# A change to a kernel

A Trainium2 kernel in Tile. Each change is traced through the code before it is run; then its result is given, and at the end why.

## The inputs

From the reference program:

~~~python
D_MODEL = 1024
BATCH = 1
SEQ = 256
DEPTH = 1
CTX_LEN = 256
GRID_W = 64
N_RET_HEADS = 4
RET_QK_DIM = 256
RET_V_DIM = 512
RET_CHUNK = 128
N_MLA_HEADS = 8
MLA_Q_RANK = 384
MLA_KV_RANK = 256
MLA_QK_NOPE = 128
MLA_QK_ROPE = 64
MLA_V_DIM = 128
Q_BLOCK = 128
N_EXPERTS = 32
TOP_K = 4
D_FF_EXPERT = D_MODEL
SWIGLU_LIMIT = 7.0
SWIGLU_ALPHA = 1.702
MOE_BLOCK = 128
ROPE_BASE = 10000.0
EPS = 1e-6
IN_COLS = (2 * N_RET_HEADS * RET_QK_DIM + 2 * N_RET_HEADS * RET_V_DIM
           + MLA_Q_RANK + MLA_KV_RANK + MLA_QK_ROPE + 2 * D_MODEL)
kernel_name = 'hybrid_retention_mla_moe_dit_block'
~~~

The reference program's inputs, by name, type and shape:

~~~text
x: float32 [1, 256, 1024]
c: float32 [1, 1024]
ctx: float32 [1, 256, 1024]
c_ctx: float32 [1024]
norm1_g: float32 [1, 1024]
norm2_g: float32 [1, 1024]
ada_w: float32 [1, 1024, 6144]
ada_b: float32 [1, 6144]
w_in: float32 [1, 1024, 8896]
ret_decay_fwd: float32 [1, 4]
ret_decay_bwd: float32 [1, 4]
mla_q_norm_g: float32 [1, 384]
mla_w_uq: float32 [1, 384, 1536]
mla_kv_norm_g: float32 [1, 256]
mla_w_ukv: float32 [1, 256, 2048]
w_branch_ret: float32 [1, 2048, 1024]
w_branch_mla: float32 [1, 1024, 1024]
w_out: float32 [1, 1024, 1024]
router_w: float32 [1, 1024, 32]
router_b: float32 [1, 32]
exp_w_gu: float32 [1, 32, 1024, 2048]
exp_b_gu: float32 [1, 32, 2048]
exp_w_down: float32 [1, 32, 1024, 1024]
exp_b_down: float32 [1, 32, 1024]
final_norm_g: float32 [1024]
~~~

## The kernel

This version passes the check below. Parts that the changes do not touch are left out, as marked.

~~~python
import math
from contextlib import ExitStack
import numpy as np
import concourse.bass as bass
import concourse.tile as tile
from concourse import mybir
from concourse._compat import with_exitstack
F32 = mybir.dt.float32
F32R = mybir.dt.float32r
BF = mybir.dt.bfloat16
I32 = mybir.dt.int32
AF = mybir.ActivationFunctionType
OP = mybir.AluOpType
AX = mybir.AxisListType
PSUM = bass.MemoryType.PSUM
D = 1024
T = 256
TA = 512
KD = D // 128
RH = 4
MH = 8
E = 32
CAP = 64
# ... lines 24 to 32 stand in the diff
C_CQ, C_CKV = 6144, 6528
C_GR, C_GM = 6848, 7872
EPS = 1e-6
LIMIT = 7.0
ALPHA = 1.702
# ... lines 38 to 51 left out
def hybrid_block(ctx: ExitStack, tc: tile.TileContext, A, out, dbg=None):
    nc = tc.nc
    dbg = dbg or {}
    def enter(stack, name, bufs=1, **kw):
        return stack.enter_context(tc.tile_pool(name=name, bufs=bufs, **kw))
# ... lines 57 to 59 left out
    cst = enter(ctx, "cst")
    keep = enter(ctx, "keep")
    psum = enter(ctx, "psum", space=PSUM)
    order = ctx.enter_context(ExitStack())
    order.enter_context(tc.manual_schedule(engines={mybir.EngineType.PE}))
    inner = ExitStack()
    inner.enter_context(tc.manual_schedule(engines={mybir.EngineType.Activation, mybir.EngineType.DVE, mybir.EngineType.Pool,
                                             mybir.EngineType.SP}))
# ... lines 68 to 76 stand in the diff
    hps = ExitStack()
    hp = enter(hps, "hp", side="right")
    mla = ExitStack()
    mk = enter(mla, "mk")
    start = ExitStack()
    sp = enter(start, "sp")
    def wtile4():
        wr.append(wr.pop(0))
        return wr[-1].tile([128, 1024], F32, name="w4")
    crow = sp.tile([16, 128], F32, name="crow")
# ... lines 87 to 93 stand in the diff
    nc.scalar.dma_start(crow[8:16], A["c_ctx"].rearrange("(k p) -> k p", p=128))
    nc.sync.dma_start(adab, A["ada_b"].rearrange("o (r n) -> (o r) n", n=512))
    nc.gpsimd.iota(jp, pattern=[[1, 128]], base=0, channel_multiplier=-1)
    nc.gpsimd.dma_start(grow[0:8], A["norm1_g"].rearrange("o (k p) -> (o k) p", p=128))
    nc.gpsimd.dma_start(grow2, A["norm2_g"].rearrange("o (j n) -> (o j) n", n=256))
    nc.gpsimd.dma_start(grow[8:11], A["mla_q_norm_g"].rearrange("o (k p) -> (o k) p", p=128))
    nc.gpsimd.dma_start(grow[11:13], A["mla_kv_norm_g"].rearrange("o (k p) -> (o k) p", p=128))
    for i, n in enumerate(("ret_decay_fwd", "ret_decay_bwd")):
        src = A[n]
        nc.gpsimd.dma_start(dec[:, i], bass.AP(tensor=src.tensor, offset=src.offset, ap=[[0, 128], [1, RH]]))
    warm = sp.tile([128, 1], F32, name="warm")
    nc.vector.memset(warm, 0.0)
    nc.scalar.activation(warm, warm, AF.Tanh)
# ... lines 107 to 113 left out
    upper = cst.tile([128, 128], BF, name="upper")
    nc.vector.tensor_scalar(upper, jp, 0.0, None, op0=OP.is_gt)
    ones = cst.tile([128, 128], BF, name="ones")
    nc.vector.memset(ones, 1.0)
    one32 = cst.tile([128, E], F32, name="one32")
# ... lines 119 to 128 stand in the diff
    def transpose(dst, src):
        n = src.shape[0]
        nc.tensor.transpose(dst, src, ident[:n, :n])
    def rsqrt(p, ss, n, mul, name="rs_y"):
        v = p.tile([128, n], F32, name="rs_v")
# ... lines 134 to 140 left out
        nc.vector.tensor_tensor(y.bitcast(I32), magic[:, :n], b, op=OP.subtract)
        for _ in range(3):
# ... lines 143 to 147 left out
            for i in range(n):
                c = slice(i, i + 1)
                nc.vector.scalar_tensor_tensor(t[:, c], y[:, c], w[:, c], y[:, c], op0=OP.mult, op1=OP.mult)
            for i in range(n):
                c = slice(i, i + 1)
                nc.vector.scalar_tensor_tensor(y[:, c], t[:, c], 1.5, y[:, c], op0=OP.add, op1=OP.mult)
        return y
    th = sp.tile([16, 128], F32, name="cth")
    nc.scalar.activation(th, crow, AF.Tanh, scale=0.5)
    nc.vector.tensor_scalar(th, th, 0.5, 0.5, op0=OP.mult, op1=OP.add)
# ... lines 158 to 165 stand in the diff
    def pairs(row, j):
        return row.rearrange("s (j p r) -> s j r p", j=j, r=2)
    def gain_cols():
        rp = pt_()
        transpose(rp[:, 0:13], grow)
        for r in range(2):
            transpose(rp[:, 16 + 4 * r:20 + 4 * r], pairs(grow2, 1)[:, 0, r])
# ... lines 173 to 179 stand in the diff
    def step(fn, spec=None):
        steps.append((spec, fn))
    def run_steps():
        specs = [s for s, _ in steps if s]
        loads = [[]]
# ... lines 185 to 189 left out
        at = [0]
# ... lines 191 to 196 left out
        def split_to(n):
            while len(ready) <= at[0]:
                split_next()
            while len(ready) < len(loaded) and sum(len(r) == 2 for r in ready[at[0] + 1:]) < n:
                split_next()
        ahead.append(split_to)
        for spec, fn in steps:
            while len(loaded) < min(at[0] + WR, len(loads) - 1):
# ... lines 205 to 217 left out
    def load(src, r0, nk, pieces, raw=False):
        n = sum(p[1] for p in pieces)
# ... lines 220 to 233 left out
    def split(src, n):
        wp.append(wp.pop(0))
        both = wp[-1].tile([128, 2, 1024], F32R, name="ws")
        hi, lo = both[:, 0], both[:, 1]
        nc.scalar.activation(hi[:, :n], src, AF.Copy)
        nc.vector.tensor_tensor(lo[:, :n], src, hi[:, :n].bitcast(F32), op=OP.subtract)
        return hi, lo
    def split_ps(hi, lo, ps):
        nc.scalar.activation(hi, ps, AF.Copy)
        nc.vector.tensor_tensor(lo, ps, hi.bitcast(F32), op=OP.subtract)
    def mm3(ps, a, b, start, stop):
        nc.tensor.matmul(ps, a[0], b[0], start=start, stop=False, skip_group_check=True)
        nc.tensor.matmul(ps, a[0], b[1], start=False, stop=False, skip_group_check=True)
        nc.tensor.matmul(ps, a[1], b[0], start=False, stop=stop, skip_group_check=True)
    B = {}
    def bank(*names, shape=(128, 512)):
        for n in names:
            B[n] = pt_(shape)
    def ada_bias(ps, r):
        nc.tensor.matmul(ps, ident[0:12, r:r + 1].to_broadcast([12, 32]), adab, start=True, stop=False)
    def ada_half(h, ks):
        for k in ks:
            def f(w, k=k):
                if h == 0 and k == 0:
                    bank("ap0")
                ap0 = B["ap0"]
                for c in range(2):
                    g = 2 * h + c
                    if k == 0:
                        ada_bias(ap0[32 * g:32 * g + 32], 2 * c + h)
                    nc.tensor.matmul(ap0[32 * g:32 * g + 32], sT[:, k], w[:, 512 * c:512 * c + 512],
                                     start=False, stop=(k == KD - 1))
            step(f, (A["ada_w"][0], 128 * k, 1, [(512 * h, 512), (1024 + 512 * h, 512)], True))
    def ada_out(h):
        s = slice(64 * h, 64 * h + 64)
        ap0 = B["ap0"]
        nc.vector.tensor_copy(ada0[s, 0:256], ap0[s, 0:256])
        nc.scalar.activation(ada0[s, 256:512], ap0[s, 256:512], AF.Copy)
    def ada_mod(h):
        s = slice(64 * h, 64 * h + 64)
        ps = pt_((128, 4, 2, 32))
        for c in range(4):
            nc.tensor.transpose(ps[:, c].rearrange("p a b -> p (a b)"), ada0[s, 128 * c:128 * c + 128], ident[s, s])
        ks = slice(4 * h, 4 * h + 4)
# ... lines 278 to 296 stand in the diff
        ss = sp.tile([128, 4], F32, name="ss")
        for t in range(4):
            junk = sp.tile([128, D], F32, name="junk")
            nc.scalar.activation(junk, x0[:, t], AF.Square, accum_out=ss[:, t:t + 1])
        r1 = rsqrt(sp, ss, 4, 1.0 / D)
        for t in range(4):
            xt = x0[:, t]
            if t % 2:
                nc.scalar.activation(xt, xt, AF.Copy, scale=r1[:, t:t + 1])
            else:
                nc.vector.tensor_scalar(xt, xt, r1[:, t:t + 1], None, op0=OP.mult)
    def xn_transposes(u):
        for k2 in range(KD // 2):
            ps = pt_((128, 2, 256))
            for i in range(2):
                k = 2 * k2 + i
                for t in range(2):
                    transpose(ps[:, i, 128 * t:128 * t + 128], x0[:, 2 * u + t, 128 * k:128 * k + 128])
            dst = xT[:, 2 * k2:2 * k2 + 2, 256 * u:256 * u + 256]
            if k2 % 2:
                nc.scalar.activation(dst, ps, AF.Copy)
            else:
                nc.vector.tensor_copy(dst, ps)
    hh = hp.tile([128, KD, TA], F32R, name="hh")
    hl = hp.tile([128, KD, TA], F32R, name="hl")
    def modulate(u, ks):
        for k in ks:
            s = slice(256 * u, 256 * u + 256)
            hf = sp.tile([128, 256], F32, name="hf", bufs=4)
            eng = nc.gpsimd if u or k % 2 else nc.vector
            eng.tensor_scalar(hf, xT[:, k, s], mod1[:, 0, u, k:k + 1], mod1[:, 1, u, k:k + 1], op0=OP.mult, op1=OP.add)
            nc.scalar.activation(hh[:, k, s], xT[:, k, s], AF.Identity, scale=mod1[:, 0, u, k:k + 1],
                                 bias=mod1[:, 1, u, k:k + 1])
            nc.vector.tensor_tensor(hl[:, k, s], hf, hh[:, k, s].bitcast(F32), op=OP.subtract)
            if "hT" in dbg:
                nc.gpsimd.dma_start(dbg["hT"][:, k, s], hf)
    def project(pieces, jobs, kks, mid=None, at=None):
        for k2 in kks:
            def f(hi, lo, k2=k2):
                for k in range(2):
                    kk = 2 * k2 + k
                    for n, (name, cut, t, a, b, first) in enumerate(jobs):
                        if mid and at == (k, n):
                            mid()
                        s = slice(128 * t, 128 * t + 128)
                        mm3(cut(B[name]), (hh[:, kk, s], hl[:, kk, s]), (hi[:, k, a:b], lo[:, k, a:b]),
                            start=(kk == 0 and first), stop=(kk == KD - 1))
# ... lines 344 to 349 stand in the diff
        project([(c0, 512)], [(n, whole, t, 0, 512, True) for t, n in enumerate(names)], kks)
    def matmul2(names, wname, r0, c0, src, k0, first, last):
        def f(hi, lo):
            ah, al = src()
            for t in range(2):
                s = slice(128 * t, 128 * t + 128)
                for k in range(2):
                    mm3(B[names[t]], (ah[:, k0 + k, s], al[:, k0 + k, s]), (hi[:, k], lo[:, k]),
                        start=(first and k == 0), stop=(last and k == 1))
        step(f, (A[wname][0], r0, 2, [(c0, 512)]))
    PCQ = ("cq0", "cq1")
    PKV = ("kv0", "kv1", "kv2", "kv3")
    def project_cq(kks):
        project([(C_CQ, 384)], [(n, lambda p: p[:, :384], t, 0, 384, True) for t, n in enumerate(PCQ)], kks)
    def project_ckv(kks, mid=None, at=None):
        project([(C_CKV, 320)], [(n, lambda p: p[:, :320], t, 0, 320, True) for t, n in enumerate(PKV)], kks, mid, at)
    def load_rows(u, name):
        step(None, lambda: nc.sync.dma_start(x0[:, 2 * u:2 * u + 2], A[name].rearrange("o (t p) d -> p (o t) d", p=128)))
    def keep_warm(n):
        for _ in range(n):
            nc.tensor.matmul(B["spare"][:, :128], ones, ones, start=True, stop=True)
    def keep_clock(n):
        step(lambda: keep_warm(n))
    def start1():
# ... lines 374 to 381 left out
        bank(*PCQ)
        bank(*PKV)
    def start2():
        ada_mod(1)
        modulate(0, range(4, KD))
# ... lines 387 to 389 left out
        modulate(1, range(6, KD))
# ... lines 391 to 393 left out
    step(lambda: bank("spare"))
    keep_clock(CLK[0])
    step(norm_rows)
    for k in range(1, KD):
# ... lines 398 to 406 left out
    step(lambda: bank("spare"))
    for k in range(KD):
# ... lines 409 to 415 left out
    M = {}
    def open_mla():
        dump("mod1", mod1)
        nc.sync.dma_start(tabm, A["tables"][:, 1024:1536])
        for q in range(4):
            nc.sync.dma_start(bgu[32 * q:32 * q + 32], A["exp_b_gu"][0, :, 512 * q:512 * q + 512])
        start.close()
        M["mp"] = enter(mla, "mp", reuse_waits="tile")
        M["mp2"] = enter(mla, "mp2", 2, reuse_waits="tile")
        mp = M["mp"]
        M["mT"] = [p.tile([128, MH, T], F32R, name="w") for p in first]
# ... lines 427 to 439 stand in the diff
            junk = t2k([128, 512])
            nc.scalar.activation(junk[:, :384], B[PCQ[t]][:, :384], AF.Square, accum_out=sq[:, t:t + 1])
        rq = rsqrt(mp, sq, 2, 1.0 / 384)
        M["n"] = []
        for t in range(2):
            n = t2k([128, 384])
            nc.vector.tensor_scalar(n, B[PCQ[t]][:, :384], rq[:, t:t + 1], None, op0=OP.mult)
            M["n"].append(n)
    def cq_rows():
        cqh, cql = M["cq"]
        for t in range(2):
            ps = pt_((128, 3, 128))
            for k in range(3):
                transpose(ps[:, k], M["n"][t][:, 128 * k:128 * k + 128])
            f = t2k([128, 3, 128])
            nc.vector.tensor_tensor(f, ps, qgc[:, :, None].to_broadcast([128, 3, 128]), op=OP.mult)
            s = slice(128 * t, 128 * t + 128)
            split_ps(cqh[:, :, s], cql[:, :, s], f)
    def ckv_norm():
        mp = M["mp"]
        sk = mp.tile([128, 4], F32, name="sk")
        for t in range(4):
            junk = t2k([128, 512])
            nc.scalar.activation(junk[:, :256], B[PKV[t]][:, :256], AF.Square, accum_out=sk[:, t:t + 1])
        rk = rsqrt(mp, sk, 4, 1.0 / 256)
        M["n"] = []
        rows = mp.tile([128, 4, 256], F32, name="pth")
        for t in range(4):
            n = rows[:, t]
            if t % 2:
                nc.vector.tensor_scalar(n, B[PKV[t]][:, :256], rk[:, t:t + 1], None, op0=OP.mult)
            else:
                nc.scalar.activation(n, B[PKV[t]][:, :256], AF.Copy, scale=rk[:, t:t + 1])
            M["n"].append(n)
        kr = t2k([128, 4, 2, 64])
        M["kr"] = kr
        for t in range(4):
            raw = B[PKV[t]][:, 256:320]
# ... lines 478 to 489 left out
    def ckv_rows():
        ckh, ckl = M["ck"]
        for u in range(2):
            ps = pt_((128, 2, 256))
# ... lines 494 to 496 left out
            s = slice(256 * u, 256 * u + 256)
            for k in range(2):
                nc.scalar.activation(ckh[:, k, s], ps[:, k], AF.Copy, scale=kvgc[:, k:k + 1])
                nc.vector.scalar_tensor_tensor(ckl[:, k, s], ps[:, k], kvgc[:, k:k + 1], ckh[:, k, s].bitcast(F32),
                                               op0=OP.mult, op1=OP.subtract)
    def kr_rows():
        ps = pt_()
# ... lines 504 to 510 stand in the diff
    step(cq_norm)
    project_ckv(range(2, 4))
    step(cq_rows)
    project_lat(C_GM, ("gm0", "gm1"), range(0, 1))
    step(ckv_norm)
    project_lat(C_GM, ("gm0", "gm1"), range(1, 3))
    step(ckv_rows)
    project_lat(C_GM, ("gm0", "gm1"), range(3, 4))
    step(lambda: gate_mla_out(0))
    sinm5 = sinm.rearrange("p (t c h f) -> p t c h f", t=2, h=2, f=16)
    def q_up(quad, kks):
        def rotate(pair):
            pr = B["pr"][:, :, pair % 2]
            pr4 = pr.rearrange("p t (c h f) -> p t c h f", h=2, f=16)
            ta = M["mp"].tile([128, 2, 128], F32, name="ta")
            tb = M["mp"].tile([128, 2, 4, 2, 16], F32, name="tb")
# ... lines 527 to 534 left out
            M["tt", pair] = tt
        for k in kks:
            def f(hi, lo, k=k):
                if k == 0:
                    bank("pq0", "pq1", shape=(128, 2, 256))
                    bank("pr", shape=(128, 2, 2, 128))
                cqh, cql = M["cq"]
                for p in range(2):
                    for i in range(2):
                        s = slice(192 * (2 * p + i), 192 * (2 * p + i) + 128)
                        mm3(B["pq%d" % p][:, i], (hi[:, 0, s], lo[:, 0, s]), (cqh[:, k], cql[:, k]),
                            start=(i + k == 0), stop=(k == 2))
                for t in range(2):
                    s = slice(128 * t, 128 * t + 128)
                    b = [w[:, 0].rearrange("p (i n) -> p i n", i=4)[:, :, 128:192] for w in (hi, lo)]
                    mm3(B["pr"][:, t].rearrange("p a (i n) -> p (a i) n", i=2), (cqh[:, k, s], cql[:, k, s]), b,
                        start=(t + k == 0), stop=(k == 2))
                if k == 2:
                    for p in range(2):
                        pair = 2 * quad + p
                        qn = M["q", pair] = [M["mp2"].tile([128, 2, 256], F32R, name=n) for n in ("qnh", "qnl")]
                        split_ps(qn[0], qn[1], B["pq%d" % p])
                        if pair == 1:
                            M["later"] = lambda: rotate(1)
                        else:
                            rotate(pair)
            step(f, (A["mla_w_uq"][0], 128 * k, 1, [(768 * quad, 768)]))
    def q_rot(pair):
        ps = pt_((128, 4, 128))
        for c in range(4):
            transpose(ps[:, c], M["tt", pair][:, c].rearrange("p d n -> p (d n)"))
        qr = M["mp2"].tile([128, 4, 128], F32R, name="qr")
        nc.scalar.activation(qr, ps, AF.Copy)
        nc.vector.tensor_tensor(qr[64:128], ps[64:128], qr[64:128].bitcast(F32), op=OP.subtract)
        M["qr"] = qr
    def kv_up(pair):
        def f(*wkv):
            ckh, ckl = M["ck"]
            kn = []
            for i in range(2):
                pk = pt_()
                for k in range(2):
                    s = slice(256 * i, 256 * i + 128)
                    mm3(pk, (wkv[0][:, k, s], wkv[1][:, k, s]), (ckh[:, k], ckl[:, k]), start=(k == 0), stop=(k == 1))
                w = M["mp2"].tile([128, 2, TA], F32R, name="kn")
                split_ps(w[:, 0], w[:, 1], pk)
                kn.append((w[:, 0], w[:, 1]))
            v = [M["mp"].tile([128, 4, 256], F32R, name=n) for n in ("mvh", "mvl")]
            for u in range(2):
                pv = pt_((128, 2, 2, 128))
                for j in range(2):
                    t = 2 * u + j
                    s = slice(128 * t, 128 * t + 128)
                    for k in range(2):
                        b = [w[:, k].rearrange("p (i n) -> p i n", i=2)[:, :, 128:256] for w in wkv]
                        mm3(pv[:, j], (ckh[:, k, s], ckl[:, k, s]), b, start=(k == 0), stop=(k == 1))
                us = slice(2 * u, 2 * u + 2)
                split_ps(v[0][:, us], v[1][:, us], pv.rearrange("p t i n -> p t (i n)"))
            M["kn"], M["v"] = kn, v
        step(f, (A["mla_w_ukv"][0], 0, 2, [(512 * pair, 512)]))
    def scores(pair):
        qnh, qnl = M["q", pair]
        M["pe"] = {}
        for t in range(2):
            s = slice(128 * t, 128 * t + 128)
            pss = [pt_(), pt_()]
            for i in range(2):
                mm3(pss[i], (qnh[:, i, s], qnl[:, i, s]), M["kn"][i], start=True, stop=False)
# ... lines 603 to 609 stand in the diff
                nc.vector.tensor_reduce(st[:, 0:1], psc, axis=AX.X, op=OP.max)
                nc.vector.tensor_scalar(st[:, 1:2], st[:, 0:1], -MLA_SCALE, None, op0=OP.mult)
                pe = t2k([128, TA])
                nc.scalar.activation(pe, psc, AF.Exp, bias=st[:, 1:2], scale=MLA_SCALE, accum_out=st[:, 2:3])
                M["pe"][t, i] = pe, st
# ... lines 615 to 617 left out
    def attend_rows():
        pts = M["pts"] = [[M["mp"].tile([128, 4, 256], F32R, name=n) for n in ("pth", "ptl")],
               [M["mp2"].tile([128, 4, 256], F32R, name="kn") for _ in range(2)]]
        for i in range(2):
            for t in range(2):
                ps = pt_((128, 4, 128))
                for j in range(4):
                    transpose(ps[:, j], M["pe"][t, i][0][:, 128 * j:128 * j + 128])
                s = slice(128 * t, 128 * t + 128)
                split_ps(pts[i][0][:, :, s], pts[i][1][:, :, s], ps)
    def attend(pair):
        mTh, mTl = M["mT"]
        pts = M["pts"]
        for i in range(2):
            head = 2 * pair + i
            po = pt_()
            for j in range(4):
                mm3(po[:, :256], [w[:, j, 128 * i:128 * i + 128] for w in M["v"]], [w[:, j] for w in pts[i]],
                    start=(j == 0), stop=(j == 3))
            split_ps(mTh[:, head], mTl[:, head], po[:, :256])
            if "mT" in dbg:
                z = t2k([128, 256])
                nc.vector.tensor_copy(z, po[:, :256])
                nc.gpsimd.dma_start(dbg["mT"][:, head], z)
    q_up(0, range(1))
# ... lines 643 to 648 stand in the diff
            step(lambda: q_rot(0))
            step(lambda: M["later"]())
        step(lambda pair=pair: scores(pair))
        if pair == 0:
# ... lines 653 to 673 stand in the diff
    def log_decay():
        ma = M["mp"].tile([128, 4, 2, RH], F32, name="ma")
        ts, tt = nc.gpsimd.tensor_scalar, nc.gpsimd.tensor_tensor
        ts(ma[:, 2], dec, 0.0, None, op0=OP.min)
        ts(ma[:, 3], dec, 0.0, None, op0=OP.max)
        tt(ma[:, 0], ma[:, 2], ma[:, 3], op=OP.subtract)
# ... lines 680 to 696 left out
    def branch_mla_out(c):
        cs = slice(512 * c, 512 * c + 512)
        for t in range(2):
            a = M["acc"][:, t, cs]
            nc.vector.scalar_tensor_tensor(a, a, 1.0, B[("bm0", "bm1")[t]], op0=OP.add, op1=OP.mult)
    for c in range(2):
# ... lines 703 to 708 stand in the diff
    R = {}
    def open_ret():
        mla.close()
        R["qp"] = enter(ret, "qp", reuse_waits="tile")
        R["qp2"] = enter(ret, "qp2", 2, reuse_waits="tile")
        qe = R["qe"] = enter(ret_early, "qe", reuse_waits="tile")
        R["qe2"] = enter(ret_early, "qe2", 2, reuse_waits="tile")
        tabr = first[1].tile([128, 2048], F32, name="w")
        R["dl"] = tabr[:, 1024:2048].rearrange("p (j n) -> p j n", j=4)
        nc.sync.dma_start(tabr[:, 0:1024], A["tables"][:, 0:1024])
        R["cos"] = tabr[:, 0:512].rearrange("p (t n) -> p t n", t=2)
        R["sin"] = tabr[:, 512:1024].rearrange("p (t n) -> p t n", t=2)
        diff = R["diff"] = qe.tile([128, 2, 256], F32, name="diff")
        nc.gpsimd.iota(diff, pattern=[[-128, 2], [1, 256]], base=0, channel_multiplier=-1,
                       allow_small_or_imprecise_dtypes=True)
        htp = enter(rows_pool, "htp", reuse_waits="tile")
        R["ht"] = [htp.tile([128, 4, D], F32R, name=n) for n in ("hth", "htl")]
    def rows_back(ks):
        for k in ks:
            for dst, srct in zip(R["ht"], (hh, hl)):
                ps = pt_((128, 4, 128))
                for t in range(4):
                    transpose(ps[:, t], srct[:, k, 128 * t:128 * t + 128].bitcast(F32))
                if srct is hh:
                    nc.scalar.activation(dst[:, :, 128 * k:128 * k + 128], ps, AF.Copy)
                else:
                    nc.vector.tensor_copy(dst[:, :, 128 * k:128 * k + 128], ps)
    def r_rows():
        rh = R["qp"].tile([128, 4, 256], F32R, name="ath")
        rl = R["qp"].tile([128, 4, 256], F32R, name="atl")
        for t in range(2):
            ps = pt_((128, 4, 128))
            for j in range(4):
                transpose(ps[:, j], R["r"][t][:, 128 * j:128 * j + 128])
            s = slice(128 * t, 128 * t + 128)
            split_ps(rh[:, :, s], rl[:, :, s], ps)
        R["rr"] = rh, rl
    def branch(h, c, done, before=None):
        def f():
            bank("pb0", "pb1")
            if h == c == 0:
                R["acc"] = R["qp"].tile([128, 2, D], F32, name="acc_r")
        step(f)
        for k2 in range(2):
# ... lines 753 to 755 left out
        def f():
            for t in range(2):
                done(c, t, R["acc"][:, t, 512 * c:512 * c + 512], B[("pb0", "pb1")[t]])
        step(f)
    def add_branch(h):
        def f(c, t, dst, ps):
            if h == 0:
                nc.scalar.activation(dst, ps, AF.Copy)
            else:
                nc.vector.tensor_tensor(dst, dst, ps, op=OP.add)
        return f
    def decay_masks(h):
        qe2, diff = R["qe2"], R["diff"]
        dl = R["dl"]
        de = qe2.tile([128, 2, 256], F32, name="tg")
# ... lines 771 to 775 left out
        de2 = qe2.tile([128, 2, 256], F32, name="tg")
        nc.scalar.activation(de2, diff, AF.Exp, scale=nlgb[:, h:h + 1], bias=lg256[:, 1, h:h + 1])
        nc.scalar.activation(dl[:, 0:2], dl[:, 0:2], AF.Exp)
        nc.gpsimd.tensor_tensor(dl[:, 2:4], dl[:, 2:4], de2, op=OP.add)
    def rotate():
        R["ra"] = []
        for t in range(2):
# ... lines 783 to 785 left out
            ra = R["qe2"].tile([128, 2, 256], F32, name="ra")
            rb = R["qe2"].tile([128, 2, 2, 2, 64], F32, name="gth")
            nc.vector.tensor_tensor(ra, f.rearrange("p (q n) -> p q n", q=2),
                                    R["cos"][:, t][:, None].to_broadcast([128, 2, 256]), op=OP.mult)
            for i in range(2):
                nc.vector.tensor_tensor(rb[:, :, :, i], f5[:, :, :, 1 - i],
                                        s4[:, :, i][:, None].to_broadcast([128, 2, 2, 64]), op=OP.mult)
            nc.vector.tensor_tensor(ra, ra, rb.rearrange("p q c h f -> p q (c h f)"), op=OP.add)
            R["ra"].append(ra)
        kc = R["qe"].tile([128, 2, 512], F32, name="sg")[:, :, 0:256]
        nc.scalar.activation(kc, B["ck"], AF.Copy)
        R["kc"] = kc
    def qk_rows():
        both = first[0].tile([128, 2, 4, 256], F32R, name="w")
        qkT = [both[:, i] for i in range(2)]
        kcT = [R["qe2"].tile([128, 2, 256], F32R, name=n) for n in ("gth", "gtl")]
        for t in range(2):
            ps = pt_((128, 4, 128))
            for j in range(4):
                transpose(ps[:, j], R["ra"][t].rearrange("p q n -> p (q n)")[:, 128 * j:128 * j + 128])
            s = slice(128 * t, 128 * t + 128)
            split_ps(qkT[0][:, :, s], qkT[1][:, :, s], ps)
        ps = pt_((128, 2, 256))
# ... lines 809 to 813 left out
    def ret_scores():
# ... lines 815 to 817 left out
        for u in range(2):
            pss = pt_((128, 2, 256))
            for j in range(2):
                s = slice(128 * j, 128 * j + 128)
                for d in range(2):
                    lhs = [w[:, 2 + d, s] for w in qkT] if u == 0 else [w[:, d, s] for w in kcT]
                    mm3(pss[:, j], lhs, [w[:, d] for w in qkT], start=(d == 0), stop=(d == 1))
            af = R["qe2"].tile([128, 2, 256], F32, name="ra")
            us = slice(2 * u, 2 * u + 2)
# ... lines 827 to 840 stand in the diff
        pgt = pt_((128, 2, 256))
        for i in range(2):
            ds_ = slice(256 * q + 128 * i, 256 * q + 128 * i + 128)
            for j in range(4):
                mm3(pgt[:, i], (hth[:, j, ds_], htl[:, j, ds_]), (ath[:, j], atl[:, j]),
                    start=(j == 0), stop=(j == 3))
        gth = R["qe2"].tile([128, 2, 256], F32R, name="gth")
        gtl = R["qe2"].tile([128, 2, 256], F32R, name="gtl")
        split_ps(gth, gtl, pgt)
        R["gt", q] = gth, gtl
    def values(h, q):
        matmul2(("po0", "po1"), "w_in", 256 * q, C_RV + 512 * h, lambda: R["gt", q], 0, q == 0, q == 3)
    def ret_norm(h):
        so = R["qe"].tile([128, 2], F32, name="so")
        for t in range(2):
            junk = R["qe2"].tile([128, 512], F32, name="tg")
            nc.scalar.activation(junk, B[("po0", "po1")[t]], AF.Square, accum_out=so[:, t:t + 1])
        ro = rsqrt(R["qe"], so, 2, 1.0 / 512)
        nc.vector.tensor_scalar(ro, ro, 0.5, None, op0=OP.mult)
# ... lines 860 to 866 stand in the diff
            R["r"].append(r)
    def gate_ret_out(c):
        for t in range(2):
            g = R["qe2"].tile([128, 512], F32, name="tg")
            nc.scalar.activation(g, B[("pg0", "pg1")[t]], AF.Tanh, scale=0.5)
# ... lines 872 to 877 left out
    for h in range(RH):
        step(lambda: (bank("qk0", "qk1"), bank("ck", shape=(128, 2, 256))))
# ... lines 880 to 883 left out
        if h == 0:
# ... lines 885 to 890 left out
            step(lambda: rows_back(range(6, KD)))
        else:
            qk(range(0, 2))
            step(lambda h=h: decay_masks(h))
            step(r_rows)
            qk(range(2, 4))
            step(rotate)
# ... lines 898 to 908 stand in the diff
                step(lambda c=c: gate_ret_out(c))
            step(lambda: open_ring())
        step(lambda: bank("po0", "po1"))
# ... lines 912 to 919 stand in the diff
        values(h, 2)
        values(h, 3)
        step(lambda h=h: ret_norm(h))
    def merge(c, t, dst, ps):
        m = M["acc"][:, t, 512 * c:512 * c + 512]
        nc.vector.scalar_tensor_tensor(dst, dst, 1.0, ps, op0=OP.add, op1=OP.mult)
# ... lines 926 to 932 left out
    slots = []
    def add_ring(n, order=None, others=(), **kw):
        new = [enter(ctx, f"ring{len(slots) + i}", reuse_waits="tile", **kw) for i in range(n)] + list(others)
        slots.extend(new[i] for i in order or range(len(new)))
        for _ in new:
# ... lines 938 to 953 left out
    todo = [(f, A[name][0, e], i) for e in range(E)
# ... lines 955 to 960 left out
    def take(f, src, i):
# ... lines 962 to 965 left out
        return fetched.pop(0)
# ... lines 967 to 971 left out
    O = {}
# ... lines 973 to 977 left out
    def open_late():
        rows_pool.close()
        late = O["late"] = enter(ctx, "late", side="right", reuse_waits="tile")
        O["x"] = late.tile([128, 2, D], F32, name="x")
        nc.gpsimd.dma_start(O["x"], A["x"].rearrange("o (t p) d -> p (o t) d", p=128))
        O["rw"] = late.tile([128, KD, E], F32, name="ct")
        nc.gpsimd.dma_start(O["rw"].rearrange("p (j r) e -> p j r e", r=2),
                            A["router_w"][0].rearrange("(j p r) e -> p j r e", p=128, r=2))
        O["rbias"] = late.tile([128, E], F32, name="rbias")
        src = A["router_b"]
        nc.gpsimd.dma_start(O["rbias"], bass.AP(tensor=src.tensor, offset=src.offset, ap=[[0, 128], [1, E]]))
        O["gate2"] = late.tile([128, 512], F32, name="gate2")
        O["mod2"] = late.tile([128, 2, KD], F32, name="mod2")
        O["gate1"] = [late.tile([128, 512], F32, name="xg", bufs=3) for _ in range(2)]
        O["x3"] = late.tile([128, 2, D], BF, name="x3")
    def close_early():
        ret_early.close()
        add_ring(RINGS[1], side="right")
        halves.append(enter(ctx, "halves", side="right", reuse_waits="tile"))
        both = halves[0].tile([128, 2, 2, KD // 2, T], F32R, name="w")
        for q in range(2):
            O["m", q] = both[:, q, 0], both[:, q, 1]
    halves = []
    def open_out():
        ret.close()
# ... lines 1003 to 1029 stand in the diff
        for k in range(KD):
            nc.tensor.matmul(ps[:, :E], mod2[:, 1, k:k + 1].to_broadcast([128, 128]), rw[:, k],
                             start=(k == 0), stop=(k == KD - 1))
        nc.vector.tensor_tensor(rbias, rbias, ps[:, :E], op=OP.add)
        nc.vector.tensor_tensor(rw, rw, mod2[:, 0][:, :, None].to_broadcast([128, KD, E]), op=OP.mult)
    def merged_rows(q):
        mh, ml = O["m", q]
        for k2 in range(2):
            ps = pt_((128, 2, 256))
            for i in range(2):
                k = 4 * q + 2 * k2 + i
                for t in range(2):
                    transpose(ps[:, i, 128 * t:128 * t + 128], M["acc"][:, t, 128 * k:128 * k + 128])
            o = slice(2 * k2, 2 * k2 + 2)
            nc.scalar.activation(mh[:, o], ps, AF.Copy, scale=0.5)
            nc.vector.scalar_tensor_tensor(ml[:, o], ps, 0.5, mh[:, o].bitcast(F32), op0=OP.mult, op1=OP.subtract)
    def w_out(q, c):
        for k2 in range(2 * q, 2 * q + 2):
            matmul2((("y00", "y01"), ("y10", "y11"))[c], "w_out", 256 * k2, 512 * c, lambda: O["m", q],
                    2 * (k2 - 2 * q), k2 == 0, k2 == 3)
    def residual(c):
        x = O["x"]
        cs = slice(512 * c, 512 * c + 512)
        if c == 0:
            O["ty"] = O["late"].tile([128, 512], F32, name="xg", bufs=3)
        for t in range(2):
            ty = O["ty"]
            nc.vector.tensor_tensor(ty, B[("y%d0" % c, "y%d1" % c)[t]], O["gate1"][c], op=OP.mult)
            nc.vector.tensor_tensor(x[:, t, cs], x[:, t, cs], ty, op=OP.add)
    def load_bdn():
        O["bdn"] = O["late"].tile([128, 512], F32, name="xg", bufs=3)
        for h in range(2):
            nc.scalar.dma_start(O["bdn"][64 * h:64 * h + E], A["exp_b_down"][0, :, 512 * h:512 * h + 512])
    def x2_rows(c):
        x, tmp = O["x"], O["tmp"]
        cs = slice(512 * c, 512 * c + 512)
        if c == 0:
            O["s2"] = O["late"].tile([128, 2, 2], F32, name="s2")
# ... lines 1068 to 1083 left out
        for t in range(2):
            O["split", c, t] = split3([p[:, t, cs] for p in O["xs"]], x[:, t, cs],
                                      tmp.tile([128, 512], F32, name="rest", bufs=2))
# ... lines 1087 to 1123 left out
    late, tmp, x, gate2, mod2, rw, rbias = (O[n] for n in ("late", "tmp", "x", "gate2", "mod2", "rw", "rbias"))
# ... lines 1125 to 1142 left out
        for ps, h, c in halves:
# ... lines 1144 to 1155 left out
    above = tmp.tile([128, 2], F32, name="above")
# ... lines 1157 to 1161 left out
    nc.vector.tensor_reduce(above, sel, axis=AX.X, op=OP.add)
# ... lines 1163 to 1193 left out
    xp = enter(ctx, "xp", side="right", reuse_waits="tile")
    xp2 = enter(ctx, "xp2", 2, side="right", reuse_waits="tile")
# ... lines 1196 to 1198 left out
        ps = pt_()
# ... lines 1200 to 1206 left out
    def gather(oh, rb, xg, k4, ne):
        w = ne * CAP
        ps = pt_((128, 4, EG * CAP))
        for t in range(2):
            rhs = oh[:, t, :ne].rearrange("p e s -> p (e s)")
            for p, part in enumerate(xs):
                for i in range(4):
                    k = 4 * k4 + i
                    nc.tensor.matmul(ps[:, i, :w], pairs(part[:, t], 4)[:, k // 2, k % 2], rhs, start=(t + p + i == 0), stop=(t + p == 3),
                                     skip_group_check=True)
# ... lines 1217 to 1230 left out
        ps = pt_((128, T))
# ... lines 1232 to 1237 left out
    def combine(ys, ct, g=None, n=CAP):
        for t in range(2):
            pss = [pt_(), pt_()]
# ... lines 1241 to 1265 left out
        nc.scalar.activation(g_, ga, AF.Tanh, scale=0.5 * ALPHA)
# ... lines 1267 to 1271 left out
        ps = pt_((128, 4, 128))
# ... lines 1273 to 1278 left out
        nc.scalar.activation(hT, ps, AF.Copy, scale=0.5)
# ... lines 1280 to 1282 left out
        py = pt_()
# ... lines 1284 to 1291 left out
    def weigh(pys):
        lo = xp.tile([128, 512], F32R, name="ga")
        hi = xp.tile([128, 512], F32R, name="up")
        for cs, py in pys:
# ... lines 1296 to 1325 left out
        ps = pt_()
# ... lines 1327 to 1370 left out
    def add_product(c):
        cs = slice(256 * c, 256 * c + 256)
        pss = [pt_((128, 2, 256)) for _ in range(2)]
        for t in range(2):
            for part in ys:
                for h in range(2):
                    nc.tensor.matmul(pss[h][:, t], ct[64 * h:64 * h + 64, 128 * t:128 * t + 128],
                                     part[64 * h:64 * h + 64, cs], start=(part is ys[0]), stop=(part is ys[1]),
                                     skip_group_check=True)
# ... lines 1380 to 1465 left out
~~~

## The check

Each version is built for the chip and then run in the instruction-level simulator with its race detector on. The run must end, and the outputs must be finite and agree with the reference within bounds. A version can fail by a data race, a semaphore race, a deadlock, NaN or inf, wrong values, a read of memory that it has not written, or a refusal by the build. The simulator fills memory that was never written with NaN and refuses most reads of bytes that still belong to an earlier tile. Tile gives a tile its slot at its first write; tiles of one tag take their slots in the order in which the code first writes them, while other ready work may be reordered; a deadlock over slots is found when the kernel is built.

## Change 1, to the kernel above

~~~diff
--- before.py
+++ after.py
@@ -24,9 +24,9 @@
 EG = 2
 NBLK = T // CAP
 RINGS = 3, 1, 4, 1
-WR = 10
+WR = 7
 AHEAD = 2
-FILL = 0, 1, 2, 1, 1, 1, 1, 1
+FILL = 0, 1, 4, 1, 3, 1, 5, 1
 MID = 4
 CLK = 60, 6, 4, 10, 20, 20, 16, 8, 16, 16
 C_RK, C_RV, C_RG = 1024, 2048, 4096
@@ -68,9 +68,9 @@
     def pt_(shape=(128, 512)):
         return psum.tile(list(shape), F32, name="ps", bufs=8)
     front = ExitStack()
+    fk = enter(front, "fk")
     wr = [enter(front, f"wr{i}") for i in range(WR)]
     wp = [enter(front, f"wp{i}") for i in range(AHEAD + 1)]
-    fk = enter(front, "fk")
     accp = enter(ctx, "accp", side="right")
     firsts = ExitStack()
     first = [enter(firsts, f"first{i}", side="right", reuse_waits="tile") for i in range(2)]
@@ -87,7 +87,7 @@
     grow = sp.tile([13, 128], F32, name="grow")
     grow2 = sp.tile([4, 256], F32, name="grow2")
     x0 = sp.tile([128, 4, D], F32, name="x0")
-    adab = fk.tile([12, 512], F32, name="adab")
+    adab = sp.tile([12, 512], F32, name="adab")
     dec = fk.tile([128, 2, RH], F32, name="dec")
     jp = sp.tile([128, 128], I32, name="jp")
     nc.sync.dma_start(crow[0:8], A["c"].rearrange("o (k p) -> (o k) p", p=128))
@@ -119,10 +119,6 @@
     nc.vector.memset(one32, 1.0)
     magic = cst.tile([128, 8], I32, name="magic")
     nc.vector.memset(magic, 0x5f3759df)
-    pick = fk.tile([128, 128], F32, name="pick")
-    nc.gpsimd.memset(pick, 0.0)
-    for g in range(4):
-        nc.gpsimd.memset(pick[32 * g:32 * g + 1], 1.0)
     slot = cst.tile([128, CAP], F32, name="slot")
     nc.gpsimd.iota(slot, pattern=[[1, CAP]], base=0, channel_multiplier=0,
                    allow_small_or_imprecise_dtypes=True)
@@ -158,8 +154,10 @@
     nc.vector.tensor_tensor(crow, crow, th, op=OP.mult)
     rp = pt_()
     transpose(rp[:, 0:16], crow)
-    sT = fk.tile([128, KD, 32], F32, name="sT")
+    sT = sp.tile([128, KD, 32], F32, name="sT")
+    sc = fk.tile([128, KD], F32, name="sc")
     nc.vector.memset(sT, 0.0)
+    nc.vector.tensor_copy(sc, rp[:, 0:KD])
     nc.vector.tensor_copy(sT[:, :, 0:2], rp[:, 0:16].rearrange("p (r k) -> p k r", r=2))
     cols = fk.tile([128, 21], F32, name="cols")
     g1c, qgc, kvgc, g2c = cols[:, 0:8], cols[:, 8:11], cols[:, 11:13], cols[:, 13:21]
@@ -173,7 +171,7 @@
         nc.vector.tensor_copy(cols[:, 0:13], rp[:, 0:13])
         nc.vector.tensor_copy(g2c.rearrange("p (j r) -> p r j", r=2), rp[:, 16:24].rearrange("p (r j) -> p r j", r=2))
     ada0 = sp.tile([128, 512], F32, name="ada0")
-    ada = fk.tile([128, 2, 512], F32, name="ada")
+    ada = fk.tile([128, 2, 2048], F32, name="ada")
     mod1 = fk.tile([128, 2, 2, KD], F32, name="mod1")
     steps = []
     ahead = [0]
@@ -278,19 +276,16 @@
         nc.vector.scalar_tensor_tensor(mod1[:, 0, :, ks], ps[:, :, 1, 0:2].rearrange("p k r -> p r k"), 1.0,
                                        g1c[:, None, ks].to_broadcast([128, 2, 4]), op0=OP.add, op1=OP.mult)
         nc.vector.tensor_copy(mod1[:, 1, :, ks], ps[:, :, 0, 0:2].rearrange("p k r -> p r k"))
-    def ada_step(q, k):
-        for i in range(2):
-            def f(w, i=i):
-                if k == 0 and i == 0:
-                    bank("ada")
-                for c in range(2):
-                    g = 2 * i + c
-                    o = B["ada"][32 * g:32 * g + 32]
-                    if k == 0:
-                        ada_bias(o, 4 * (q + 1) + g)
-                    nc.tensor.matmul(o, sT[:, k], w[:, 512 * c:512 * c + 512], start=False, stop=(k == KD - 1))
-                if k == KD - 1 and i == 1:
-                    nc.scalar.activation(ada[:, q], B["ada"], AF.Copy)
+    def ada_start():
+        nc.gpsimd.memset(ada, 0.0)
+        nc.gpsimd.dma_start(ada[0:1].rearrange("o q n -> o (q n)"), A["ada_b"][:, 2048:6144])
+    ada_todo = [(q, k, i) for q in range(2) for k in range(KD) for i in range(2)]
+    def more_ada(n):
+        for _ in range(n):
+            q, k, i = ada_todo.pop(0)
+            def f(w, q=q, k=k, i=i):
+                a = ada[:, q, 1024 * i:1024 * i + 1024]
+                nc.vector.scalar_tensor_tensor(a, w, sc[:, k:k + 1], a, op0=OP.mult, op1=OP.add)
             step(f, (A["ada_w"][0], 128 * k, 1, [(2048 * (q + 1) + 1024 * i, 1024)], True))
     xT = sp.tile([128, KD, TA], F32, name="xT")
     def norm_rows():
@@ -344,6 +339,23 @@
             step(f, (A["w_in"][0], 256 * k2, 2, pieces))
     def whole(p):
         return p
+    def filler(c0, names, done):
+        got = {}
+        def piece(kk):
+            k = kk % 2
+            def f(*w):
+                if kk == 0:
+                    bank(*names)
+                if w:
+                    got["w"] = w
+                hi, lo = got["w"]
+                for t, n in enumerate(names):
+                    s = slice(128 * t, 128 * t + 128)
+                    mm3(B[n], (hh[:, kk, s], hl[:, kk, s]), (hi[:, k], lo[:, k]), start=(kk == 0), stop=(kk == KD - 1))
+            step(f, None if k else (A["w_in"][0], 128 * kk, 2, [(c0, 512)]))
+            if kk == KD - 1:
+                step(done)
+        return [lambda kk=kk: piece(kk) for kk in range(KD)]
     def project_lat(c0, names, kks=range(4)):
         if kks[0] == 0:
             step(lambda: bank(*names))
@@ -427,13 +439,14 @@
         M["cq"] = [mp.tile([128, 3, T], F32R, name=n) for n in ("cqh", "cql")]
         M["ck"] = [mp.tile([128, 2, TA], F32R, name=n) for n in ("ckh", "ckl")]
         M["krh"] = mp.tile([128, TA], F32R, name="krh")
-        M["krl"] = mp.tile([64, TA], F32R, name="krl")
+        M["krl"] = mp.tile([128, TA], F32R, name="krl")
         M["acc"] = accp.tile([128, 2, D], F32, name="acc_m")
     bgu = keep.tile([128, 512], F32, name="bgu")
     def t2k(shape):
         return M["mp2"].tile(list(shape), F32, name="t2k", bufs=6)
     def cq_norm():
         open_mla()
+        ada_start()
         mp = M["mp"]
         sq = mp.tile([128, 2], F32, name="sq")
         for t in range(2):
@@ -504,7 +517,7 @@
         for t in range(4):
             transpose(ps[:, 128 * t:128 * t + 128], M["kr"][:, t].rearrange("p a b -> p (a b)"))
         nc.scalar.activation(M["krh"], ps, AF.Copy)
-        nc.vector.tensor_tensor(M["krl"], ps[0:64], M["krh"][0:64].bitcast(F32), op=OP.subtract)
+        nc.vector.tensor_tensor(M["krl"], ps, M["krh"].bitcast(F32), op=OP.subtract)
     def gate_mla_out(c):
         for t in range(2):
             nc.scalar.activation(M["acc"][:, t, 512 * c:512 * c + 512], B[("gm0", "gm1")[t]], AF.Tanh, scale=0.5)
@@ -603,7 +616,7 @@
             for i in range(2):
                 q = M["qr"][:, 2 * t + i]
                 nc.tensor.matmul(pss[i], q, M["krh"], start=False, stop=False, skip_group_check=True)
-                nc.tensor.matmul(pss[i], q[0:64], M["krl"], start=False, stop=True, skip_group_check=True)
+                nc.tensor.matmul(pss[i], q, M["krl"], start=False, stop=True, skip_group_check=True)
             for i in range(2):
                 psc = pss[i]
                 st = M["mp2"].tile([128, 4], F32, name="smx", bufs=4)
@@ -643,6 +656,18 @@
     step(kr_rows)
     q_up(0, range(1, 3))
     npair = MH // 2
+    sg0 = fk.tile([128, 2, 512], F32, name="sg0")
+    def gate_out(sg, tmp):
+        for t in range(2):
+            pg = B[("pg0", "pg1")[t]]
+            tg = tmp()
+            nc.scalar.activation(tg, pg, AF.Tanh, scale=0.5)
+            nc.vector.scalar_tensor_tensor(sg[:, t], tg, 1.0, pg, op0=OP.add, op1=OP.mult)
+    fills = (filler(C_GM + 512, ("gm0", "gm1"), lambda: gate_mla_out(1)) +
+             filler(C_RG, ("pg0", "pg1"), lambda: gate_out(sg0, lambda: t2k([128, 512]))))
+    def fill(n):
+        for _ in range(n):
+            fills.pop(0)()
     for pair in range(npair):
         kv_up(pair)
         if pair == 0:
@@ -653,21 +678,14 @@
             q_up(1, range(2))
         if pair == 1:
             q_up(1, range(2, 3))
-            project_lat(C_GM + 512, ("gm0", "gm1"), range(1))
-        if pair == 2:
-            project_lat(C_GM + 512, ("gm0", "gm1"), range(1, 2))
-        n = sum(FILL[:2 * pair])
-        for k in range(FILL[2 * pair]):
-            ada_step(0, n + k)
-        if pair == 3:
-            project_lat(C_GM + 512, ("gm0", "gm1"), range(2, 4))
-            step(lambda: gate_mla_out(1))
+        fill(FILL[2 * pair])
+        more_ada(2)
         step(attend_rows)
         if pair + 1 < npair:
             step(lambda pair=pair: q_rot(pair + 1))
-        for k in range(FILL[2 * pair + 1]):
-            ada_step(0, n + FILL[2 * pair] + k)
+        fill(FILL[2 * pair + 1])
         step(lambda pair=pair: attend(pair))
+        more_ada(1)
     ls = fk.tile([128, 3, 2, RH], F32, name="ls")
     lg, lg256 = ls[:, 0], ls[:, 1]
     nlgb = ls[:, 2, 1]
@@ -703,6 +721,8 @@
         step(lambda: bank("bm0", "bm1"))
         for k2 in range(4):
             matmul2(("bm0", "bm1"), "w_branch_mla", 256 * k2, 512 * c, lambda: M["mT"], 2 * k2, k2 == 0, k2 == 3)
+            if k2 % 2:
+                more_ada(1)
         step(lambda c=c: branch_mla_out(c))
     ret, ret_early = ExitStack(), ExitStack()
     rows_pool = ExitStack()
@@ -827,14 +847,6 @@
             nc.vector.scalar_tensor_tensor(af, pss, 1.0 / 16, R["dl"][:, us], op0=OP.mult, op1=OP.mult)
             split_ps(ath[:, us], atl[:, us], af)
         R["at"] = ath, atl
-    def gate_out():
-        sg = R["qe"].tile([128, 2, 512], F32, name="sg")
-        for t in range(2):
-            pg = B[("pg0", "pg1")[t]]
-            tg = R["qe2"].tile([128, 512], F32, name="tg")
-            nc.scalar.activation(tg, pg, AF.Tanh, scale=0.5)
-            nc.vector.scalar_tensor_tensor(sg[:, t], tg, 1.0, pg, op0=OP.add, op1=OP.mult)
-        R["sg"] = sg
     def against_rows(q):
         ath, atl = R["at"]
         hth, htl = R["ht"]
@@ -860,7 +872,7 @@
         R["r"] = []
         for t in range(2):
             r = R["qp2"].tile([128, 512], F32, name="r")
-            nc.vector.scalar_tensor_tensor(r, B[("po0", "po1")[t]], ro[:, t:t + 1], R["sg"][:, t],
+            nc.vector.scalar_tensor_tensor(r, B[("po0", "po1")[t]], ro[:, t:t + 1], (R["sg"] if h else sg0)[:, t],
                                            op0=OP.mult, op1=OP.mult)
             if "r" in dbg:
                 nc.gpsimd.dma_start(dbg["r"][:, t, 512 * h:512 * h + 512], r)
@@ -898,11 +910,17 @@
             branch(h - 1, 0, add_branch(h - 1))
             step(qk_rows)
             branch(h - 1, 1, add_branch(h - 1))
-        ada_step(1, 2 * h)
+        if h:
+            project_lat(C_RG + 512 * h, ("pg0", "pg1"), range(1))
+        more_ada(1)
         step(ret_scores)
-        ada_step(1, 2 * h + 1)
-        project_lat(C_RG + 512 * h, ("pg0", "pg1"))
-        step(gate_out)
+        more_ada(1)
+        if h:
+            project_lat(C_RG + 512 * h, ("pg0", "pg1"), range(1, 4))
+            def gate_head():
+                R["sg"] = R["qe"].tile([128, 2, 512], F32, name="sg")
+                gate_out(R["sg"], lambda: R["qe2"].tile([128, 512], F32, name="tg"))
+            step(gate_head)
         if h == RH - 1:
             for c in range(2):
                 project_lat(C_GR + 512 * c, ("pg0", "pg1"))
@@ -912,8 +930,10 @@
         step(lambda: against_rows(0))
         step(lambda: against_rows(1))
         values(h, 0)
+        more_ada(1)
         step(lambda: against_rows(2))
         values(h, 1)
+        more_ada(1)
         step(lambda: against_rows(3))
         if h == RH - 1:
             step(lambda: open_late())
@@ -1003,27 +1023,23 @@
         dump("merged", M["acc"])
         O["tmp"] = enter(tmps, "tmp", side="right", reuse_waits="tile")
     def gates():
-        mod2, rw, rbias = O["mod2"], O["rw"], O["rbias"]
+        mod2 = O["mod2"]
         for i in range(2):
-            s = slice(32 * i, 32 * i + 32)
             ps = pt_()
-            nc.tensor.matmul(ps, pick[s], ada[s, 0], start=True, stop=True)
+            nc.tensor.matmul(ps, one32[:, 0:1].to_broadcast([128, 128]), ada[:, 0, 512 * i:512 * i + 512],
+                             start=True, stop=True)
             nc.scalar.activation(O["gate1"][i], ps, AF.Copy)
         ps = pt_()
         for i in range(2):
-            s = slice(32 * (2 + i), 32 * (2 + i) + 32)
-            nc.tensor.matmul(ps[64 * i:64 * i + 64], pick[s, 0:64], ada[s, 1], start=True, stop=True)
+            nc.tensor.matmul(ps[64 * i:64 * i + 64], one32[:, 0:1].to_broadcast([128, 64]),
+                             ada[:, 1, 1024 + 512 * i:1536 + 512 * i], start=True, stop=True)
         nc.scalar.activation(O["gate2"], ps, AF.Copy)
-        for q in (1, 0):
-            pc = pt_((128, 4, 4, 32))
-            for c in range(4):
-                transpose(pc[:, c].rearrange("p a b -> p (a b)"), pairs(ada[:, q], 2)[:, c // 2, c % 2])
-            for g in range(2):
-                if q == 1:
-                    nc.vector.scalar_tensor_tensor(mod2[:, 0, 4 * g:4 * g + 4], pc[:, :, g, 0], 1.0,
-                                                   g2c[:, 4 * g:4 * g + 4], op0=OP.add, op1=OP.mult)
-                else:
-                    nc.vector.tensor_copy(mod2[:, 1, 4 * g:4 * g + 4], pc[:, :, 2 + g, 0])
+        pc = pt_((128, 2, KD))
+        for i, part in enumerate((ada[:, 1, 0:1024], ada[:, 0, 1024:2048])):
+            for k in range(KD):
+                nc.tensor.matmul(pc[:, i, k:k + 1], pairs(part, 4)[:, k // 2, k % 2], one32[:, 0:1], start=True, stop=True)
+        nc.vector.scalar_tensor_tensor(mod2[:, 0], pc[:, 0], 1.0, g2c, op0=OP.add, op1=OP.mult)
+        nc.vector.tensor_copy(mod2[:, 1], pc[:, 1])
     def router_weights():
         mod2, rw, rbias = O["mod2"], O["rw"], O["rbias"]
         ps = pt_()
~~~

### Trace

1. Hunks in diff order.
- `WR` 10 to 7; `FILL` becomes 0,1,4,1,3,1,5,1.
- `fk` is entered before the `wr` and `wp` pools.
- `adab` and `sT` move from `fk` to `sp`; `pick` goes; `sc` [128,8] is new, copied from `rp`.
- `ada` grows from [128,2,512] to [128,2,2048].
- `ada_step` (PE, bank `ada`) becomes `ada_start` and `more_ada` (DVE multiply-add in SBUF).
- `filler` is new: eight pieces, with weights taken at even `kk` and kept in `got["w"]` for odd `kk`.
- `krl` goes to 128 partitions, and its subtraction and matmul follow.
- `cq_norm` calls `ada_start`. `sg0` is new, `gate_out` takes arguments, and `fills` replaces the printed `project_lat` calls.
- `more_ada` calls are spread around; heads 1 to 3 project their own gate; head 0 uses `sg0`.
- `gates` reduces over partitions with ones.

2. Do the counts close? `fills` holds 8 + 8 = 16 pieces and `FILL` sums to 0+1+4+1+3+1+5+1 = 16. `ada_todo` holds 2·8·2 = 32. The pair loop pops 4·(2+1) = 12, the mla output 2·2 = 4, and the heads 4·4 = 16, in all 32. Neither list is popped empty or left over.

3. Space. `ada` adds 12 KiB per partition and `sg0` 4 KiB. `pick`, `sT` and `adab` take 3.5 KiB from `fk`, and three `wr` pools give 12 KiB back. `sp` gains 3 KiB. The total cannot be formed from the printed lines; the net growth at any one time is a few KiB.

4. Is `ada` right? `ada_start` zeroes it, then writes bias row 0 from `ada_b[:, 2048:6144]`, which is 4096 values for 2·2048. The DMA overlaps the memset's bytes, and Tile orders that pair. `sc[:, k]` is `rp[:, k]`, the transposed row k of `crow`, hence c[128k+p], with SiLU already applied. The weight rows `128 * k` match. A sum over partitions then gives the bias once plus the product. `w` is F32 in SBUF and `sc[:, k:k+1]` is a [P,1] scalar, both legal on VectorE.

5. Does `gates` read the right quarters? Columns 2048 to 3071 are gate1, `ada[:, 0, 0:1024]`. Shift2 is `ada[:, 0, 1024:2048]`, scale2 is `ada[:, 1, 0:1024]`, gate2 is `ada[:, 1, 1024:2048]`. The slices agree. `pairs(part, 4)[:, k // 2, k % 2]` is [128,128] with step 2, the stationary operand; the output is [128,1]. Sixteen groups in one bank, each of a single matmul, each start and stop. The PSUM page of the Trainium skill says a start clears the bits and not the data, so earlier columns survive. The interleave agrees with that of `g2c`.

6. `krl`: `M["kr"]` is transposed to 128 rows, so `ps` is full and `krh` and `krl` both have 128 rows. Rows 64 to 127 of `q` hold the low part, so the wider matmul adds low times low, a more exact product. Values hold.

7. `adab` and `sT` in `sp`: `start.close()` runs in `open_mla`. The remaining users are `ada_bias` and `ada_half`, both in the start phase. Closed by the removal of `ada_step`.

8. Order of the filler pieces. Pair 0: piece 0 of gm. Pair 1: pieces 1 to 4, then 5. Pair 2: pieces 6 and 7, `gate_mla_out(1)`, rg piece 0; then rg 1. Pair 3: rg 2 to 6, then rg 7 and `gate_out(sg0, ...)`. `sg0` is written before head 0's `ret_norm`.

9. Question: how long does `got["w"]` stay valid? `split` rotates `wp.append(wp.pop(0))` over `AHEAD + 1` = 3 pools of one buffer each. A tile therefore lives until the third later split. In the passing code each step used its split weights only within itself. Now odd pieces have spec None and read the tile of an earlier step.

10. Number the splits from piece 0; `more_ada` loads are raw and take no `wp` tile. S0 = gm piece 0 (end of pair 0), S1 = `kv_up(1)`, S2 = `q_up(1, range(2, 3))`, S3 = gm piece 2. Pools: S0 p0, S1 p1, S2 p2, S3 p0. Piece 1, which reads S0, stands between the steps of S2 and S3. Without look-ahead this would hold.

11. With look-ahead: `split_to(n)` splits until `sum(len(r) == 2 for r in ready[at[0] + 1:])` reaches n, so n pairs beyond the current one. Three pools fit n = 2: the current one and two ahead. At the step of S1 = `kv_up(1)` the two ahead are S2 and S3. So S3's Activation copy into p0 is issued around `kv_up(1)`, while S0 in p0 is still to be read by piece 1. The call site and its n are in left-out lines 205 to 217; `AHEAD = 2` and the pool count are what is printed.

12. What does that write wait for? The slot of S0 is released only after all accessors, piece 1's matmuls among them. Activation, DVE and PE are all under `manual_schedule`, so nothing after S3's copy on Activation overtakes it. PE order from there: `kv_up(1)`, `scores(1)`, `q_up(1, 2)`, piece 1.
If the split comes before the body of `kv_up(1)`, then `split_ps(w[:, 0], w[:, 1], pk)` is behind it on Activation, and `scores(1)` on PE needs `M["kn"]`. PE waits for Activation, which waits for piece 1, later on PE. That is a cycle.

13. If the split comes after the body? Then `kn` is ready. Live banks are `pq0`, `pq1`, `pr` (opened by `q_up(1, range(2))` in pair 0 and finished only at k = 2) and `gm0`, `gm1` (opened by piece 0): five of `bufs=8`. `scores(1)` needs `pss` twice, four banks, and three are free. The fourth needs the `AF.Exp` of one of the first two to finish, which sits on Activation behind S3. The same cycle closes.

14. Other crossings. Piece 4 (S4) to piece 5: no split step lies between, and S5 and S6 fill the other two pools. rg 0 to rg 1 and rg 6 to rg 7 are alike. Only piece 0 to piece 1 spans two foreign split steps, because `FILL[1]` is odd and alone before pair 1.

15. Weighing. The arithmetic and the counts hold. The one fault is a weight tile held across two foreign splits with a ring of three and a look-ahead of two, on manually ordered queues. It would be found when the kernel is built, as a wait that cannot be met. The doubt lies in the left-out call of `split_to`: a look-ahead of one at this stage would put S3's split only at the step of S2, after `scores(1)`, and could escape. The forecast is a deadlock over the `ws` slot.

Verdict before the run: it deadlocks (chance of passing: 27 in 100).

### Result

The version deadlocked.

~~~text
DeadlockException: Deadlock detected!
Tile ws_1325 (needed by I-1326, InstActivation from kernel.py::236) is waiting for a slot of tag 'ws' (without tag= or offset=, a tile's tag is its name) of pool 'wp0' (bufs=1); all of that tag's slots are held by ws_1184.
Tile ps_1365 (needed by I-1366, InstMatmult from kernel.py::243) is waiting for a slot of tag 'ps' (without tag= or offset=, a tile's tag is its name) of pool 'psum' (bufs=8); all of that tag's slots are held by ps_1187, ps_1188, ps_1189, ps_1282, ps_1283, ps_1328, ps_1338, ps_1350.
Tile w4_1496 (needed by I-1497, InstDMACopy from kernel.py::228) is waiting for a slot of tag 'w4' (without tag= or offset=, a tile's tag is its name) of pool 'wr5' (bufs=1); all of that tag's slots are held by w4_1231.
If the tiles on a line above must be live at the same time, raise bufs= for their tag or give some of them another tag.
  line 1478, in kernel: with tile.TileContext(nc) as tc:
~~~

## Trying a fix

Steps 11 and 12 found this: `ws_1325` in `wp0` is S3's split, `ws_1184` is S0; PE stops at `ps_1365`, the second `pv` of `kv_up(1)`, before `scores(1)`. Each even piece needs its odd partner before another split step; even `FILL` entries supply that everywhere.

~~~diff
--- before.py
+++ after.py
@@ -27,5 +27,5 @@
 WR = 7
 AHEAD = 2
-FILL = 0, 1, 4, 1, 3, 1, 5, 1
+FILL = 0, 2, 2, 2, 2, 2, 4, 2
 MID = 4
 CLK = 60, 6, 4, 10, 20, 20, 16, 8, 16, 16
~~~

The sum stays 16, and each call of `fill` now takes whole pairs, so piece 1 reads S0 before `kv_up(1)` splits further. With `gm0` and `gm1` open beside `pq0`, `pq1` and `pr`, `scores(1)` adds two banks per turn: seven of eight. Later faults may have been hidden, in the left-out ring steps. The cycle itself is closed, so passing is likelier than not. Chance of passing: 77 in 100.

The patched version passed the check.

The patched version passed in the simulator, not on a chip; the cycle over `wp0` is gone, and no second fault showed. It cures the fault: no filler tile outlives its pair. All hunks stay; only the spread of the 16 pieces moves. The pairs 4 and 5, 8 and 9, and 14 and 15 had only steps without a `ws` split between them, so no run shows that they needed mending. A fourth `wp` pool, untested, is another place. That each even piece needs its odd partner before another split step is safe, but stricter than necessary: a split step may stand between them if nothing that PE must do up to the odd piece waits for work behind the blocked split.

## Why change 1 failed

The code decides the case: with one-buffer `wp` pools refilled in turn, the last reader of a `ws` tile must not wait, itself or through work ahead of it on its manually ordered queue, for work queued behind the look-ahead split that refills the tile's pool. `filler` broke this by keeping an even piece's tile in `got["w"]` across pair 1's split steps. Before change 1, the printed split users consumed each split inside its own step.

On a chip. The build stops while the instructions are being ordered, so no program exists and nothing reaches a chip.

The trace in hindsight. Steps 9 to 12 decide the case and hold: weights kept across steps, S0 and S3 in one pool, and the split standing ahead of the body of `kv_up(1)`.

Step 12 places PE's stop through `scores(1)` needing `M["kn"]`; the message puts it earlier, inside `kv_up(1)`. Step 13's five live banks were the useful count, applied there to a branch that was not taken.

Step 11 could not read the call of `split_to`, which is left out. The numbers in the message, which tiles and instructions share, settle the doubt in step 15: from `ws_1325` to `ps_1328`, `ps_1338`, `ps_1350` and `ps_1365` they advance by 3, 10, 12 and 15, as the split, the two `pk` turns with the two `v` tiles, and the first `pv` turn of `kv_up` do. So the split came before the body. The patched version keeps three pools, the look-ahead and `WR = 7` and passes, which bears out the cause; the `w4` line of the message was no separate fault. The recounts hold: 16 pieces, 32 `more_ada` items.

To carry over. When a step starts to reuse a weight tile split in an earlier step, count the splits that the look-ahead issues before the last reader, against the number of pools. Then check whether that reader, on its manually ordered engine, stands behind work that itself waits for the blocked split.
